# Rescheduling the compressed-attention transposes against the stick-breaking query/key panels, with a swap of their PSUM banks

A Trainium2 kernel in raw Bass, reviewed for correctness before it was run.

## The reference

~~~python
import math
import jax, jax.numpy as jnp
from jax import lax
import numpy as np
D_MODEL = 1024
BATCH = 1
SEQ = 512
DEPTH = 1
HEAD_DIM = 64
NSA_HEADS = 8
NSA_KV_HEADS = 2
NSA_GROUP = NSA_HEADS // NSA_KV_HEADS
SB_HEADS = 8
CMP_LEN = 32
CMP_STRIDE = 16
CMP_HIDDEN = 256
SEL_LEN = 64
SEL_TOPK = 4
WINDOW = 512
Q_BLOCK = 128
N_BUCKETS = 32
MAX_DISTANCE = 128
D_FF = 4 * D_MODEL
EPS = 1e-6
NEG = -1e30
FORCE_BONUS = 1e4
NSA_Q_W = NSA_HEADS * HEAD_DIM
NSA_KV_W = NSA_KV_HEADS * HEAD_DIM
SB_W = SB_HEADS * HEAD_DIM
SPLITS = (NSA_Q_W, 6 * NSA_KV_W, 3 * NSA_HEADS, 3 * SB_W, 2 * D_MODEL)
IN_COLS = sum(SPLITS)
kernel_name = 'hybrid_nsa_stickbreaking_block'
def rmsnorm(x, g):
    xf = x.astype(jnp.float32)
    y = xf * lax.rsqrt(jnp.mean(xf * xf, axis=-1, keepdims=True) + EPS)
    return y * g.astype(jnp.float32)
def t5_bucket(dist):
    n = jnp.maximum(dist, 0)
    max_exact = N_BUCKETS // 2
    nf = jnp.maximum(n, 1).astype(jnp.float32)
    large = max_exact + (jnp.log(nf / max_exact) / math.log(MAX_DISTANCE / max_exact)
                         * (N_BUCKETS - max_exact)).astype(jnp.int32)
    return jnp.where(n < max_exact, n, jnp.minimum(large, N_BUCKETS - 1))
def compress_blocks(kv, pe, w1, b1, w2):
    b, t, g, dh = kv.shape
    n_cmp = (t - CMP_LEN) // CMP_STRIDE + 1
    idx = np.arange(n_cmp)[:, None] * CMP_STRIDE + np.arange(CMP_LEN)[None, :]
    blocks = kv[:, idx] + pe[None, None, :, None, :]
    flat = blocks.transpose(0, 1, 3, 2, 4).reshape(b, n_cmp, g, CMP_LEN * dh)
    hid = jax.nn.gelu(flat @ w1 + b1)
    return hid @ w2
def nsa_attention(q, kv, gate_logits, rel_bias, cmp_k, cmp_v):
    b, t = q.shape[:2]
    g, hg, dh = NSA_KV_HEADS, NSA_GROUP, HEAD_DIM
    scale = dh ** -0.5
    qg = q.reshape(b, t, g, hg, dh)
    k_c, v_c, k_s, v_s, k_w, v_w = (kv[:, :, i] for i in range(6))
    tbl = rel_bias.reshape(N_BUCKETS, g, hg)
    pos = jnp.arange(t)
    kc = compress_blocks(k_c, *cmp_k)
    vc = compress_blocks(v_c, *cmp_v)
    n_cmp = kc.shape[1]
    c_start = np.arange(n_cmp) * CMP_STRIDE
    dist_c = pos[:, None] - jnp.asarray(c_start + CMP_LEN - 1)[None, :]
    valid_c = dist_c >= 0
    bias_c = jnp.moveaxis(tbl[t5_bucket(dist_c)], (2, 3), (0, 1))
    s_c = (jnp.einsum('btgjd,bcgd->bgjtc', qg, kc) * scale + bias_c).astype(jnp.float32)
    p_c = jax.nn.softmax(jnp.where(valid_c, s_c, NEG), axis=-1) * valid_c
    o_cmp = jnp.einsum('bgjtc,bcgd->btgjd', p_c, vc)
    n_sel = t // SEL_LEN
    s_start = np.arange(n_sel) * SEL_LEN
    overlap = ((c_start[:, None] < s_start[None, :] + SEL_LEN)
               & (c_start[:, None] + CMP_LEN > s_start[None, :])).astype(np.float32)
    imp = jnp.einsum('bgjtc,cn->bgtn', p_c, jnp.asarray(overlap))
    blk = jnp.arange(n_sel)[None, :]
    sel_ok = jnp.asarray(s_start)[None, :] <= pos[:, None]
    forced = (blk == (pos // SEL_LEN)[:, None]) | (blk == 0)
    score = jnp.where(forced, imp + FORCE_BONUS, jnp.where(sel_ok, imp, -FORCE_BONUS))
    _, sel_idx = lax.top_k(score, SEL_TOPK)
    ks_blk = k_s.reshape(b, n_sel, SEL_LEN, g, dh).transpose(0, 3, 1, 2, 4)
    vs_blk = v_s.reshape(b, n_sel, SEL_LEN, g, dh).transpose(0, 3, 1, 2, 4)
    gather = jax.vmap(jax.vmap(lambda arr, i: arr[i]))
    kw_pad = jnp.pad(k_w, ((0, 0), (WINDOW, 0), (0, 0), (0, 0)))
    vw_pad = jnp.pad(v_w, ((0, 0), (WINDOW, 0), (0, 0), (0, 0)))
    g_idx = jnp.arange(g)[None, :, None, None, None]
    offs = jnp.arange(SEL_LEN)
    def block(s0):
        tq = s0 + jnp.arange(Q_BLOCK)
        qb = lax.dynamic_slice_in_dim(qg, s0, Q_BLOCK, axis=1)
        ib = lax.dynamic_slice_in_dim(sel_idx, s0, Q_BLOCK, axis=2)
        kb = gather(ks_blk, ib)
        vb = gather(vs_blk, ib)
        kpos = ib[..., None] * SEL_LEN + offs
        dist_s = tq[:, None, None] - kpos
        valid_s = (dist_s >= 0)[:, :, None]
        bias_s = jnp.moveaxis(tbl[t5_bucket(dist_s), g_idx], -1, 2)
        s_s = (jnp.einsum('bqgjd,bgqkld->bgjqkl', qb, kb) * scale + bias_s).astype(jnp.float32)
        s_s = jnp.where(valid_s, s_s, NEG).reshape(b, g, hg, Q_BLOCK, SEL_TOPK * SEL_LEN)
        p_s = jax.nn.softmax(s_s, axis=-1)
        o_s = jnp.einsum('bgjqn,bgqnd->bqgjd', p_s,
                         vb.reshape(b, g, Q_BLOCK, SEL_TOPK * SEL_LEN, dh))
        kwb = lax.dynamic_slice_in_dim(kw_pad, s0, WINDOW + Q_BLOCK, axis=1)
        vwb = lax.dynamic_slice_in_dim(vw_pad, s0, WINDOW + Q_BLOCK, axis=1)
        kpos_w = s0 - WINDOW + jnp.arange(WINDOW + Q_BLOCK)
        dist_w = tq[:, None] - kpos_w[None, :]
        valid_w = (dist_w >= 0) & (dist_w < WINDOW) & (kpos_w >= 0)[None, :]
        bias_w = jnp.moveaxis(tbl[t5_bucket(dist_w)], (2, 3), (0, 1))
        s_w = (jnp.einsum('bqgjd,bkgd->bgjqk', qb, kwb) * scale + bias_w).astype(jnp.float32)
        p_w = jax.nn.softmax(jnp.where(valid_w, s_w, NEG), axis=-1)
        o_w = jnp.einsum('bgjqk,bkgd->bqgjd', p_w, vwb)
        return o_s, o_w
    o_sel, o_win = lax.map(block, jnp.arange(t // Q_BLOCK) * Q_BLOCK)
    o_sel = jnp.moveaxis(o_sel, 0, 1).reshape(b, t, g, hg, dh)
    o_win = jnp.moveaxis(o_win, 0, 1).reshape(b, t, g, hg, dh)
    gts = jax.nn.sigmoid(gate_logits).reshape(b, t, g, hg, 3)
    o = gts[..., 0:1] * o_cmp + gts[..., 1:2] * o_sel + gts[..., 2:3] * o_win
    return o.reshape(b, t, NSA_HEADS * dh)
def stick_breaking_attention(q, k, v):
    b, t, h, dh = q.shape
    scale = dh ** -0.5
    kpos = jnp.arange(t)
    def block(s0):
        qb = lax.dynamic_slice_in_dim(q, s0, Q_BLOCK, axis=1)
        z = jnp.einsum('bqhd,bkhd->bhqk', qb, k).astype(jnp.float32) * scale
        tq = s0 + jnp.arange(Q_BLOCK)
        causal = kpos[None, :] < tq[:, None]
        log_beta = jax.nn.log_sigmoid(z)
        log_keep = jnp.where(causal, log_beta - z, 0.0)
        later = lax.cumsum(log_keep, axis=3, reverse=True) - log_keep
        a = jnp.where(causal, jnp.exp(log_beta + later), 0.0)
        return jnp.einsum('bhqk,bkhd->bqhd', a, v)
    o = lax.map(block, jnp.arange(t // Q_BLOCK) * Q_BLOCK)
    return jnp.moveaxis(o, 0, 1).reshape(b, t, h * dh)
def setup_inputs(seed: int = 0) -> dict:
    key = jax.random.key(seed)
    ks = jax.random.split(key, 20)
    def nrm(k, shape, scale):
        return jax.random.normal(k, shape, jnp.float32) * scale
    flat_in = CMP_LEN * HEAD_DIM
    return {
        'x': nrm(ks[0], (BATCH, SEQ, D_MODEL), 1.0),
        'norm_attn': 1.0 + nrm(ks[1], (DEPTH, D_MODEL), 0.1),
        'w_in': nrm(ks[2], (DEPTH, D_MODEL, IN_COLS), D_MODEL ** -0.5),
        'rel_bias': nrm(ks[3], (N_BUCKETS, NSA_HEADS), 0.5),
        'cmp_k_pe': nrm(ks[4], (DEPTH, CMP_LEN, HEAD_DIM), 0.1),
        'cmp_k_w1': nrm(ks[5], (DEPTH, flat_in, CMP_HIDDEN), flat_in ** -0.5),
        'cmp_k_b1': nrm(ks[6], (DEPTH, CMP_HIDDEN), 0.02),
        'cmp_k_w2': nrm(ks[7], (DEPTH, CMP_HIDDEN, HEAD_DIM), CMP_HIDDEN ** -0.5),
        'cmp_v_pe': nrm(ks[8], (DEPTH, CMP_LEN, HEAD_DIM), 0.1),
        'cmp_v_w1': nrm(ks[9], (DEPTH, flat_in, CMP_HIDDEN), flat_in ** -0.5),
        'cmp_v_b1': nrm(ks[10], (DEPTH, CMP_HIDDEN), 0.02),
        'cmp_v_w2': nrm(ks[11], (DEPTH, CMP_HIDDEN, HEAD_DIM), CMP_HIDDEN ** -0.5),
        'w_up_nsa': nrm(ks[12], (DEPTH, NSA_Q_W, D_MODEL), NSA_Q_W ** -0.5),
        'w_up_sb': nrm(ks[13], (DEPTH, SB_W, D_MODEL), SB_W ** -0.5),
        'w_out': nrm(ks[14], (DEPTH, D_MODEL, D_MODEL), D_MODEL ** -0.5),
        'norm_mlp': 1.0 + nrm(ks[15], (DEPTH, D_MODEL), 0.1),
        'w_ff1': nrm(ks[16], (DEPTH, D_MODEL, D_FF), D_MODEL ** -0.5),
        'w_ff2': nrm(ks[17], (DEPTH, D_FF, D_MODEL), D_FF ** -0.5),
        'norm_final': 1.0 + nrm(ks[18], (D_MODEL,), 0.1),
    }
def reference(x, norm_attn, w_in, rel_bias, cmp_k_pe, cmp_k_w1, cmp_k_b1, cmp_k_w2,
              cmp_v_pe, cmp_v_w1, cmp_v_b1, cmp_v_w2, w_up_nsa, w_up_sb, w_out,
              norm_mlp, w_ff1, w_ff2, norm_final):
    b, t, _ = x.shape
    split_at = np.cumsum(SPLITS)[:-1].tolist()
    for layer in range(DEPTH):
        h = rmsnorm(x, norm_attn[layer])
        proj = h @ w_in[layer]
        q_n, kv_n, g_n, qkv_s, g_m = jnp.split(proj, split_at, axis=-1)
        o_nsa = nsa_attention(
            q_n.reshape(b, t, NSA_HEADS, HEAD_DIM),
            kv_n.reshape(b, t, 6, NSA_KV_HEADS, HEAD_DIM),
            g_n.reshape(b, t, NSA_HEADS, 3),
            rel_bias,
            (cmp_k_pe[layer], cmp_k_w1[layer], cmp_k_b1[layer], cmp_k_w2[layer]),
            (cmp_v_pe[layer], cmp_v_w1[layer], cmp_v_b1[layer], cmp_v_w2[layer]))
        qkv = qkv_s.reshape(b, t, 3, SB_HEADS, HEAD_DIM)
        o_sb = stick_breaking_attention(qkv[:, :, 0], qkv[:, :, 1], qkv[:, :, 2])
        merge = jax.nn.sigmoid(g_m.reshape(b, t, 2, D_MODEL))
        mixed = merge[:, :, 0] * (o_nsa @ w_up_nsa[layer]) + merge[:, :, 1] * (o_sb @ w_up_sb[layer])
        x = x + mixed @ w_out[layer]
        h = rmsnorm(x, norm_mlp[layer])
        x = x + jnp.square(jax.nn.relu(h @ w_ff1[layer])) @ w_ff2[layer]
    return rmsnorm(x, norm_final)
_drawn_inputs = setup_inputs
def setup_inputs(seed=0):
    import zlib
    import numpy as np
    out = dict(_drawn_inputs(seed))
    spreads = {}
    factors = {'cmp_k_pe': 24.838, 'cmp_k_b1': 64.0, 'cmp_v_pe': 3.828, 'cmp_v_b1': 8.0}
    for name, (base, spread) in spreads.items():
        noise = np.random.default_rng([zlib.crc32(name.encode()), seed]).standard_normal(out[name].shape)
        drawn = base * np.exp(spread * noise) if base else spread * noise
        out[name] = __import__('jax').numpy.asarray(drawn.astype(out[name].dtype))
    for name, factor in factors.items():
        out[name] = (out[name] * factor).astype(out[name].dtype)
    return out
~~~

## The kernel before

This version passed the check below.

Parts that the change does not touch are left out, as marked.

~~~python
import math
from contextlib import ExitStack
import numpy as np
import concourse.bass as bass
from concourse import mybir
F32 = mybir.dt.float32
F32R = mybir.dt.float32r
BF16 = mybir.dt.bfloat16
U32 = mybir.dt.uint32
ALU = mybir.AluOpType
ACT = mybir.ActivationFunctionType
AX = mybir.AxisListType
P = 128
T = 512
D = 1024
KT = D // P
RT = T // P
DH = 64
H = 8
G = 2
HG = H // G
PAIRS = 4
CL, CS = 32, 16
NC = (T - CL) // CS + 1
CM = 256
CI = CL * DH // P
NB = T // 64
TOPK = 4
BUCKETS = 32
FT = 4 * D // P
QF = 4
EPS = 1e-6
ALL = slice(0, P)
GROUP = [slice(0, DH), slice(DH, P)]
HALF = [slice(0, T // 2), slice(T // 2, T)]
BIG = 1e30
FORCE = 1e4
P_CK, P_CV, P_V, P_KS, P_KW, P_QN = 0, 1, 2, 4, 5, 6
P_SV, P_SQK, P_GM = 10, 14, 22
P_UP = P_GM + 16
P_OUT = P_UP + 8
P_FF = P_OUT + 8
FF_ORDER = [(1, 0), (1, 1), (2, 0), (1, 2), (2, 1), (1, 3), (2, 2), (2, 3)]
NPANEL = P_FF + 8 * len(FF_ORDER)
RING = 4
GM_IN_ATT = 12
GM_SB = 4
UNITS = PAIRS * 2 * G * RT
SB_BEFORE = [24] + [12] * 7
SB_BEHIND = [12] + [0] * 7
NS_PRODUCTS = [0, 0, 24] + [3, 2, 1, 4, 3, 2, 1, 4, 2, 2, 1, 4, 3, 2, 1, 4, 2, 2, 1, 4] * 3 + [0]
def bank_plan():
    order = [(("pan", 0), 0), (("pan", 1), 1), (("v", 0), 2), ("rms", 5), (("v", 1), 3), ("vec0", 6), ("vec1", 7),
             ("rcol", 4), ("gn", 7), (("pan", 4), 0), ("gnT", 3), (("pan", 5), 1), ("dt", 6),
             (("hid", 0), 5), (("pan", 6), 0), (("hid", 1), 6), (("pan", 7), 1),
             (("pan", 8), 0), ("kcvc", 7), (("pan", 9), 1)]
    sv = [(("sv", i), 2 + i % 2) for i in range(4)]
    cs = [(("cs", r), 4 + r % 2) for r in range(RT)]
    ct = [(("ct", r), 6 + r % 2) for r in range(RT)]
    order += [sv[0], sv[1], cs[0], sv[2], sv[3], cs[1]]
    for i in range(8):
        order.append((("pan", P_SQK + i), i % 2 + (4 if i >= 6 else 0)))
        if i in (0, 2, 4, 7):
            order.append(ct[i // 2])
        if i in (1, 3):
            order.append(cs[2 + i // 2])
    order += [(("z", h, i), 3 * (h % 2) + i) for h in range(H) for i in range(3)]
    order += [(("osb", p), 6) for p in range(PAIRS)]
    order += [(("gm", i), 6 if i > GM_SB and i % 2 == 0 else 7) for i in range(16)]
    order += [(("s", u), u % 3) for u in range(UNITS)]
    order += [(("t", u), 3 + u % 2) for u in range(UNITS)]
    order += [(("ons", p), 5) for p in range(PAIRS)]
    for n in range(KT):
        order += [(("up0", n), 2 * (n % 2)), (("up1", n), 2 * (n % 2) + 1)]
    order += [(("out", n), 4 + n % 2) for n in range(KT)]
    order += [("rms2", 6)]
    for s, (which, q) in enumerate(FF_ORDER):
        order += [(("ff", s, n), n % 4 if which == 1 else 4 + n % 2) for n in range(8 if s < 7 else 4)]
    order += [(("end", t, n), 4 * t + n) for t in range(2) for n in range(4)]
    order += [(("rms3", t), t) for t in range(2)]
    seen, use = {}, {}
    for name, b in order:
        assert name not in use, name
        use[name] = (b, seen.get(b, 0))
        seen[b] = seen.get(b, 0) + 1
    return use
USE = bank_plan()
def panel_product(p):
    if P_V <= p < P_V + 2:
        return "v", 1
    if P_SV <= p < P_SV + 4:
        return "sv", (p - P_SV) // 2 * 2 + 1
    if p < P_GM:
        return "pan", p
    if p < P_UP:
        return "gm", p - P_GM
    if p < P_OUT:
        return "up1", p - P_UP
    if p < P_FF:
        return "out", p - P_OUT
    return "ff", (p - P_FF) // 8, (p - P_FF) % 8
def ff_use(stage, n, q, i):
    b, use = USE[("ff", stage, n)]
    bq, per_q = USE[("ff", stage + 2, n)]
    bi, per_i = USE[("ff", stage, n + RING)]
    assert b == bq == bi
    return [b, use + (per_q - use) * q + (per_i - use) * i]
def unit(u):
    run, r = divmod(u, RT)
    p, bg = divmod(run, 2 * G)
    return p, bg // G, bg % G, r, run
def block_kernel(nc, xT, panels, w_gn, norms, rel_bias, pe, w1, b1, w2, onehot, cst, outT):
    with ExitStack() as ctx:
        top = [nc.sbuf_base + (-nc.sbuf_base) % 64]
        fence = ctx.enter_context(nc.sbuf_tensor("arena", [P, (nc.sbuf_usable_end - top[0] - 256) // 4], F32))
        limit = nc.sbuf_usable_end
        def place(name, shape, dt=F32, at=None):
            size = int(np.prod(shape[1:])) * (2 if dt == BF16 else 4)
            size += (-size) % 64
            start = top[0] if at is None else at
            if at is None:
                top[0] += size
            assert start + size <= limit, (name, start + size - limit)
            return nc.alloc_sbuf_tensor_at(name, shape, dt, offset=start)
        def sem(name):
            return ctx.enter_context(nc.semaphore(name))
        wraw = [place(f"wraw{i}", [P, 8, P]) for i in range(RING)]
        whi = place("whi", [P, RING, 8, P], F32R)
        wlo = place("wlo", [P, RING, 8, P], F32R)
        rstd_b = place("rstd_b", [P, T])
        tmp_at = top[0]
        tmp = place("tmp", [P, 2, T])
        ones = place("ones", [P, P])
        nrm = place("nrm", [P, 3, KT])
        epsc = place("epsc", [P, 1])
        onec = place("onec", [P, 1])
        after_kept = top[0]
        hh = place("hh", [P, KT, T], F32R)
        hl = place("hl", [P, KT, T], F32R)
        at_q = top[0]
        qn = [place(f"qn{g}", [P, PAIRS, T], F32R) for g in range(G)]
        kn_h = place("kn_h", [P, 2, T], F32R)
        kn_l = place("kn_l", [P, 2, T], F32R)
        at_sbq = top[0]
        sq_h = place("sq_h", [P, PAIRS, T], F32R)
        sq_l = place("sq_l", [P, PAIRS, T], F32R)
        at_sbk = top[0]
        sk_h = place("sk_h", [P, PAIRS, T], F32R)
        sk_l = place("sk_l", [P, PAIRS, T], F32R)
        at_sbv = top[0]
        sv = place("sv", [P, RT, H * DH])
        nv = place("nv", [P, RT, 2, P])
        at_g = top[0]
        hank = place("hank", [P, PAIRS, G, T])
        at_gm = top[0]
        gm = place("gm", [P, GM_IN_ATT, T])
        small = top[0]
        ident = place("ident", [P, P])
        tables = place("tables", [P, 2 * NB + 1 + NB])
# ... lines 160 to 166 left out
        blk_bf = place("blk_bf", [2 * NB, G, T], BF16)
        rcol = place("rcol", [P, RT])
        gate = place("gate", [P, RT, H, 3])
        dmat = place("dmat", [P, H, 56])
        kc = place("kc", [P, G, 2, 32], F32R)
# ... lines 172 to 213 left out
        KOFF = [0, T, 2 * T, T + 3 * P]
        KLEN = [T - P * k for k in range(RT)]
        SBW = 2 * T + 2 * P
# ... lines 217 to 220 left out
        ns = [place(f"ns{i}", [P, T], at=at_sbk + 2048 * i) for i in range(4)]
        pt = [place(f"pt{i}", [P, RT, T], at=at_sbk + 8192 + 8192 * i) for i in range(2)]
        gm2 = place("gm2", [P, 16 - GM_IN_ATT, T], at=at_g)
        mx = [place(f"mx{i}", [P, T], at=at_sbk + 16384 + 2048 * i) for i in range(4)]
# ... lines 225 to 231 left out
        bank = [ctx.enter_context(nc.psum_tensor(f"bank{i}", [P, T], F32)) for i in range(8)]
# ... lines 233 to 274 left out
        vf = nc.dram_tensor("bias_by_distance", [H, 2 * T], F32, kind="Internal").ap()
        def gate_tile(i):
            return gm[:, i, :] if i < GM_IN_ATT else gm2[:, i - GM_IN_ATT, :]
        SB_A = [(0, 0, T), (1, T, 2 * T), (2, 2 * T, SBW)]
# ... lines 279 to 355 left out
        def _(act):
            A = nc.scalar.activation
# ... lines 358 to 427 left out
            ps = result(act, "gnT")
            emptied(A(gate[:].rearrange("p r h b -> p (r h b)"), ps[:, 0:RT * 3 * H], ACT.Exp, scale=-1.0), "gnT")
            split(6)
            split(7)
# ... lines 432 to 578 left out
        def _(dve):
            V = nc.vector
# ... lines 581 to 604 left out
            ps = result(dve, "rcol")
            ins = V.tensor_copy(rcol[:], ps[:].rearrange("p (r t) -> p r t", r=RT)[:, :, 0])
            emptied(ins, "rcol")
            stored(dve, "rcol")
# ... lines 609 to 614 left out
            for i in range(2):
                values(("v", i), i, [nv[:, r].rearrange("p a b -> p (a b)") for r in range(RT)], 2 * P)
            ps = result(dve, "gn")
            ins = V.tensor_tensor(gsb[:], ps[0:3 * H, :], rstd_b[0:3 * H, :], ALU.mult)
# ... lines 619 to 652 left out
                ins = V.scalar_tensor_tensor(out=tmp[:, i % 2], in0=ps[:], scalar=scale, in1=rstd_b[:],
                                             op0=ALU.mult, op1=ALU.mult)
                emptied(ins, name)
                dve.wait_ge(t_hi, i + 1)
                for a, lo, hi in parts:
                    ins = V.tensor_tensor(lo, tmp[a, i % 2], hi.bitcast(F32), ALU.subtract)
                ins.then_inc(t_lo, 1)
            def evac_queries(j):
                evac(("pan", P_QN + j), -DH ** -0.5, *((GROUP[g], qn[g][GROUP[1 - g], j], qn[g][GROUP[g], j]) for g in range(G)))
            evac(("pan", P_KS), 1.0, (ALL, kn_l[:, 1], kn_h[:, 1]))
            evac(("pan", P_KW), 1.0, (ALL, kn_l[:, 0], kn_h[:, 0]))
            evac_queries(0)
            evac_queries(1)
            evac_queries(2)
            ps = result(dve, "kcvc")
            V.tensor_copy(kc32[:], ps[:, 0:2 * 32].rearrange("p (g c) -> p g c", g=G)).then_inc(kc_cp, 1)
            emptied(V.tensor_copy(vc[:], ps[:, 64:192].rearrange("p (g d) -> p g d", g=G)), "kcvc")
            evac_queries(3)
            dve.wait_ge(kc_split, 1)
            V.tensor_tensor(kc[:, :, 1], kc32[:], kc[:, :, 0].bitcast(F32), ALU.subtract).then_inc(kc_split, 1)
            def cmp_scores(r):
                dview = dmat[:, :, 30 + 8 * r - NC + 1:30 + 8 * r + 1][:, :, ::-1]
                if r:
                    dve.wait_ge(c_exp, r)
                ps = result(dve, ("cs", r))[:].rearrange("p (h a c) -> p h a c", h=H, a=2)
                V.tensor_tensor(c_t[:], ps[:, :, 0, 0:NC], dview, ALU.add).then_inc(c_bias, 1)
                dve.wait_ge(c_bias, r + 1)
                emptied(V.tensor_tensor(c_t[:], ps[:, :, 1, 0:NC], c_t[:], ALU.add), ("cs", r))
                stored(dve, ("cs", r))
                V.tensor_reduce(c_m[:, 0, :], c_t[:], AX.X, ALU.min).then_inc(c_min, 1)
                dve.wait_ge(c_min, r + 1)
                V.tensor_tensor(c_t[:], c_t[:], c_m[:, 0, :].unsqueeze(2).to_broadcast([P, H, NC]), ALU.subtract).then_inc(c_sub, 1)
            sel = [0]
            def step(ins):
                sel[0] += 1
                ins.then_inc(c_link, 1)
                dve.wait_ge(c_link, sel[0])
            def cmp_probs(r):
                dve.wait_ge(c_exp, r + 1)
                pr, pg = c_p[:, r % 2], c_g[:, r % 2]
                step(V.tensor_reduce(c_m[:, 1, :], pr[:, :, 0:NC], AX.X, ALU.add))
                step(V.reciprocal(c_m[:, 2, :], c_m[:, 1, :]))
                if r == 0:
                    step(V.tensor_scalar(c_m[:, 2, :], c_m[:, 2, :], rowvalid, None, ALU.mult))
                step(V.tensor_tensor(pr[:, :, 0:NC], pr[:, :, 0:NC], c_m[:, 2, :].unsqueeze(2).to_broadcast([P, H, NC]), ALU.mult))
                if r >= 2:
                    ct_read(r - 2)
                V.tensor_tensor(pg[:, :, 0:NC], pr[:, :, 0:NC], gate[:, r, :, 0].unsqueeze(2).to_broadcast([P, H, NC]), ALU.mult).then_inc(c_pready, 1)
                if r < 2:
                    return
                step(V.tensor_reduce(c_s[:, :, 1:1 + NC], pr.rearrange("p (g j) c -> p g c j", g=G)[:, :, 0:NC, :], AX.X, ALU.add))
                row = c_s[:].ap[0]
                win = bass.AP(c_s[:].tensor, c_s[:].offset, [list(row), [40, G], [4, NB], [1, 5]])
                step(V.tensor_reduce(c_i[:], win, AX.X, ALU.add))
                step(V.tensor_tensor(c_i[:], c_i[:], scoreadd[:, r - 2, :].unsqueeze(1).to_broadcast([P, G, NB]), ALU.add))
                for g in range(G):
                    step(V.max(c_8[:, g, :], c_i[:, g, :]))
                for g in range(G):
                    step(V.max_index(c_x[:, g, :], c_8[:, g, :], c_i[:, g, :]))
                step(V.tensor_copy(c_f[:], c_x[:]))
                for g in range(G):
                    step(V.tensor_tensor(c_e[:, g], iota8.unsqueeze(2).to_broadcast([P, NB, TOPK]),
                                         c_f[:, g, 0:TOPK].unsqueeze(1).to_broadcast([P, NB, TOPK]), ALU.is_equal))
                step(V.tensor_reduce(c_k[:], c_e[:], AX.X, ALU.max))
                V.tensor_scalar(c_k[:], c_k[:], -BIG, BIG, ALU.mult, ALU.add).then_inc(c_pready, 1)
            def ct_read(r):
                ps = result(dve, ("ct", r))
                ins = V.tensor_copy(pct[:, :, P * r:P * r + P], ps[:, 0:2 * P].rearrange("p (g t) -> p g t", g=G))
                if r >= 2:
                    ins = V.tensor_copy(maskT[:, r - 2, :], ps[0:2 * NB, 2 * P:3 * P])
                emptied(ins, ("ct", r))
            for t in (c_p, c_g, c_s):
                step(V.memset(t[:], 0.0))
            svd = [sv[:, r] for r in range(RT)]
            def sb_values(i):
                values(("sv", i), i % 2, [sv[:, r, 2 * P * (i // 2):2 * P * (i // 2) + 2 * P] for r in range(RT)], 2 * P)
            sb_values(0)
            sb_values(1)
            cmp_scores(0)
            sb_values(2)
            sb_values(3)
            cmp_probs(0)
            cmp_scores(1)
            for i in range(8):
                p, qk = divmod(i, 2)
                d_h, d_l = (sk_h, sk_l) if qk else (sq_h, sq_l)
                evac(("pan", P_SQK + i), 1.0 if qk else DH ** -0.5, (ALL, d_l[:, p], d_h[:, p]))
                if i == 1:
                    cmp_probs(1)
                    cmp_scores(2)
                if i == 3:
                    cmp_probs(2)
                    cmp_scores(3)
                if i == 5:
                    cmp_probs(3)
            for r in (2, 3):
                ct_read(r)
            def gate_logit(i):
                if i == GM_SB:
                    stick_pv_done(dve, H - 1)
                emptied(V.tensor_tensor(gate_tile(i), result(dve, ("gm", i))[:], rstd_b[:], ALU.mult), ("gm", i))
            def o_low(name, hi, lo, n):
                ps = result(dve, name)
                dve.wait_ge(o_hi, n + 1)
                emptied(V.tensor_tensor(lo, ps[:], hi.bitcast(F32), ALU.subtract), name)
            for h in range(H):
                w, b = ew[h % 2], 3 * (h % 2)
                if h >= 2:
                    stick_pv_done(dve, h - 2)
                for i, lo, hi in SB_A:
                    result(dve, ("z", h, i))
                    V.tensor_scalar(w[:, lo:hi], bank[b + i][:, 0:hi - lo], 40.0, None, ALU.min).then_inc(zc, 1)
                if h % 2 == 1 and h >= 3:
                    o_low(("osb", (h - 3) // 2), sq_h[:, (h - 3) // 2], sq_l[:, (h - 3) // 2], (h - 3) // 2)
                if h % 2 == 0 and h:
                    gate_logit(h // 2)
                for i, lo, hi in SB_A:
                    dve.wait_ge(zl, 3 * h + i + 1)
                    V.tensor_tensor(w[:, lo:hi], bank[b + i][:, 0:hi - lo], w[:, lo:hi], ALU.max).then_inc(zs, 1)
                if h == 0:
                    gate_logit(0)
                for i, lo, hi in SB_A:
                    dve.wait_ge(zh, 3 * h + i + 1)
                    V.tensor_tensor(sp_l[h % 2][:, lo:hi], w[:, lo:hi], sp_h[h % 2][:, lo:hi].bitcast(F32), ALU.subtract).then_inc(zlo, 1)
            gate_logit(GM_SB)
            o_low(("osb", PAIRS - 1), sq_h[:, PAIRS - 1], sq_l[:, PAIRS - 1], PAIRS - 1)
            for i in range(UNITS + 5):
                if i < UNITS:
                    p, br, g, r, run = unit(i)
                    n = P * (r + 1)
                    ps = result(dve, ("s", i))
                    if i % (UNITS // PAIRS) == 0:
                        dve.wait_ge(hank_in[p], 16)
                    if i >= 4:
                        result(dve, ("t", i - 4))
                    emptied(V.tensor_tensor_reduce(ns[i % 4][:, 0:n], ps[:, 0:n], hank[:, p, g, 0:n][:, ::-1], 1.0, 3.0e38,
                                                   ALU.add, ALU.min, nmin[:, i % 4:i % 4 + 1]), ("s", i))
                u = i - 1
                if 0 <= u < UNITS:
                    p, br, g, r, run = unit(u)
                    n = P * (r + 1)
                    dve.wait_ge(s_exp, u + 1)
                    V.reciprocal(rec[:, u % 4:u % 4 + 1], rsum[:, u % 4:u % 4 + 1]).then_inc(s_rec, 1)
                    dve.wait_ge(s_rec, u + 1)
                    V.tensor_scalar(ns[u % 4][:, 0:n], ns[u % 4][:, 0:n], rec[:, u % 4:u % 4 + 1],
                                    gate[:, r, g * HG + p, 2 - br:3 - br], ALU.mult, ALU.mult).then_inc(s_nrm, 1)
                if i % 10 == 3:
                    gate_logit(GM_SB + 1 + i // 10)
                if i >= 16 and i % 16 == 4:
                    p = i // 16 - 1
                    o_low(("ons", p), qn[0][:, p], qn[1][:, p], PAIRS + p)
            for i in range(GM_IN_ATT, 16):
                gate_logit(i)
            for n in range(KT):
                a, b = mx[2 * (n % 2)], mx[2 * (n % 2) + 1]
                dve.wait_ge(sig_done, 2 * n + 2)
                if n >= 2:
                    dve.wait_ge(m_lo, n - 1)
                for i, t in ((0, a), (1, b)):
                    ps = result(dve, (f"up{i}", n))
                    ins = V.tensor_tensor(t[:], ps[:], gate_tile(n + 8 * i), ALU.mult)
                    emptied(ins, (f"up{i}", n))
                stored(dve, ("up0", n))
                stored(dve, ("up1", n))
                V.tensor_tensor(a[:], a[:], b[:], ALU.add).then_inc(mxs, 1)
                dve.wait_ge(m_hi, n + 1)
                V.tensor_tensor(hl[:, n], a[:], hh[:, n].bitcast(F32), ALU.subtract).then_inc(m_lo, 1)
            dve.wait_ge(xres_in, 16)
            def add_sq(n, sq, acc, got, done):
                dve.wait_ge(got, n + 1)
                if n == 0:
                    V.tensor_copy(acc, sq).then_inc(done, 1)
                else:
                    dve.wait_ge(done, n)
                    V.tensor_tensor(acc, acc, sq, ALU.add).then_inc(done, 1)
            for n in range(KT):
                ps = result(dve, ("out", n))
                ins = V.tensor_tensor(x_res[:, n], ps[:], x_res[:, n], ALU.add)
                emptied(ins, ("out", n))
                add_sq(n, tmp[:, n % 2], mx[0][:], x_sq, x_ss)
                dve.wait_ge(h2hi, n + 1)
                V.scalar_tensor_tensor(out=h2l[:, n], in0=x_res[:, n], scalar=nrm[:, 1, n:n + 1], in1=h2h[:, n].bitcast(F32),
                                       op0=ALU.mult, op1=ALU.subtract).then_inc(h2lo, 1)
            dve.wait_ge(rs2, 1)
            def hidden_tile(name, n, nr, row, peeled=False):
                t = tmp[:, n % 2]
                ps = result(dve, name)
                if not (peeled and n < 2):
                    dve.wait_ge(r_lo, nr - 1)
                V.tensor_scalar(t, ps[:], 0.0, None, ALU.max).then_inc(r_pos, 1)
                dve.wait_ge(r_pos, nr + 1)
                emptied(V.tensor_tensor(t, ps[:], t, ALU.mult), name)
# ... lines 845 to 879 left out
        def _(pe_):
            M = nc.tensor.matmul
# ... lines 882 to 905 left out
                for i, name in enumerate(names):
                    if name is None:
                        continue
                    claim(pe_, name)
                    b = bank[USE[name][0]]
                    for a in range(2):
                        r = 2 * i + a
                        for k in range(KT):
                            lh, ll = hh[:, k, P * r:P * r + P], hl[:, k, P * r:P * r + P]
                            o = b[:, 2 * P * a:2 * P * a + 2 * P]
                            ins = three(o, lh, ll, whi[:, s:s + 2, k, :], wlo[:, s:s + 2, k, :], k == 0, k == KT - 1)
                    filled(ins, name)
            panel(0, ("pan", 0), hh, hl, ready=h_lo)
            panel(1, ("pan", 1), hh, hl)
            value_panels(P_V, [("v", 0)])
            b = claim(pe_, "rms")
            pe_.wait_ge(set_done, 4)
            pe_.wait_ge(sqs_done, KT)
            filled(M(b[:], ones[:], sqs[:], start=True, stop=True), "rms")
            value_panels(P_V, [None, ("v", 1)])
            pe_.wait_ge(table_in, 16 * 3)
            for i in range(2):
                b = claim(pe_, f"vec{i}")
                filled(M(b[0:H, :], relx[:], oneh[:, T * i:T * i + T], start=True, stop=True), f"vec{i}")
            b = claim(pe_, "rcol")
            pe_.wait_ge(rst, 1)
            for r in range(RT):
                ins = nc.tensor.transpose(b[:, P * r:P * r + P], rstd_b[:, P * r:P * r + P], ident[:])
            filled(ins, "rcol")
            b = claim(pe_, "gn")
            pe_.wait_ge(gn_split, 2)
            for k in range(KT):
                ins = three(b[0:3 * H, :], gn_h[:, k, :], gn_l[:, k, :], hh[:, k, :], hl[:, k, :], k == 0, k == KT - 1)
            filled(ins, "gn")
            panel(4, ("pan", 4), hh, hl)
            b = claim(pe_, "gnT")
            stored(pe_, "gn")
            for r in range(RT):
                ins = nc.tensor.transpose(b[:, 3 * H * r:3 * H * r + 3 * H], gsb[:, P * r:P * r + P], ident[0:3 * H, 0:3 * H])
            filled(ins, "gnT")
            panel(5, ("pan", 5), hh, hl)
            b = claim(pe_, "dt")
            pe_.wait_ge(dt_in, 16)
            for h in range(H):
                ins = nc.tensor.transpose(b[:, 56 * h:56 * h + 55], dts[:, h, :], ident[0:55, 0:55])
            filled(ins, "dt")
            def hidden(i):
                b = claim(pe_, ("hid", i))
                pe_.wait_ge(bm_done, 2 + 2 * (i + 1))
                pe_.wait_ge(cmp_in, 16 * 7)
                for m in range(2):
                    for c in range(CI):
                        ins = M(b[:, 64 * m:64 * m + G * NC], w1s[i][:, c, P * m:P * m + P], bm[i][:, c, :], start=(c == 0), stop=(c == CI - 1))
                filled(ins, ("hid", i))
            hidden(0)
            panel(6, ("pan", 6), hh, hl)
            hidden(1)
            panel(7, ("pan", 7), hh, hl)
            panel(8, ("pan", 8), hh, hl)
            b = claim(pe_, "kcvc")
            for i in range(2):
                stored(pe_, ("hid", i))
            for m in range(2):
                M(b[:, 0:64], w2k[:, m].rearrange("p a d -> p (a d)"), hidTk[:, m].rearrange("p g c -> p (g c)"),
                  start=(m == 0), stop=(m == 1))
            for g in range(G):
                for m in range(2):
                    ins = M(b[:, 64 + 64 * g:128 + 64 * g],
                            hidTv[:, m, g].rearrange("p j c -> p (j c)"), w2v[:, m, :],
                            start=(m == 0), stop=(m == 1))
            filled(ins, "kcvc")
            panel(9, ("pan", 9), hh, hl)
            def cmp_scores(r):
                pe_.wait_ge(kc_split, 2)
                pe_.wait_ge(t_lo, 6)
                b = claim(pe_, ("cs", r))
                for h in range(H):
                    g, j = divmod(h, HG)
                    ins = M(b[:, 64 * h:64 * h + 64], qn[g][:, j, P * r:P * r + P], kc[:, g].rearrange("p a c -> p (a c)"),
                            start=True, stop=True)
                filled(ins, ("cs", r))
            def cmp_transpose(r):
                b = claim(pe_, ("ct", r))
                pe_.wait_ge(c_pready, [1, 2, 4, 6][r])
                for g in range(G):
                    ins = nc.tensor.transpose(b[:, P * g:P * g + P], c_g[:, r % 2, HG * g:HG * g + HG, :].rearrange("p j c -> p (j c)"), ident[:])
                if r >= 2:
                    ins = nc.tensor.transpose(b[0:2 * NB, 2 * P:3 * P], c_k[:].rearrange("p g n -> p (g n)"), ident[:])
                filled(ins, ("ct", r))
            value_panels(P_SV, [("sv", 0), ("sv", 1)])
            cmp_scores(0)
            value_panels(P_SV + 2, [("sv", 2), ("sv", 3)])
            cmp_scores(1)
            for i in range(8):
                panel(P_SQK + i, ("pan", P_SQK + i), hh, hl)
                if i in (0, 2, 4, 7):
                    cmp_transpose(i // 2)
                if i in (1, 3):
                    cmp_scores(2 + i // 2)
            def gate_products(first, count):
                while count:
                    i, m = divmod(first, 24)
                    n = min(count, 24 - m)
                    panel(P_GM + i, ("gm", i), hh, hl, m, m + n)
                    first, count = first + n, count - n
            def logits(h):
                p, a = h // 2, slice(64 * (h % 2), 64 * (h % 2) + 64)
                b = 3 * (h % 2)
                for i in range(3):
                    claim(pe_, ("z", h, i))
                pe_.wait_ge(t_lo, 6 + 2 * p + 2)
                for k in (0, 1, 3, 2):
                    o = bank[b + KOFF[k] // T][:, KOFF[k] % T:KOFF[k] % T + KLEN[k]]
                    kk = slice(P * k, P * k + P)
                    three(o, sk_h[a, p, kk], sk_l[a, p, kk], sq_h[a, p, P * k:T], sq_l[a, p, P * k:T],
                          k != 3, False, skip_group_check=True)
                    ins = M(o[:, 0:P], ident_bf[:], diag_bf[:], start=False, stop=False, skip_group_check=True)
                    if k != 1:
                        filled(ins, ("z", h, KOFF[k] // T))
            def stick_sums(h):
                b = 3 * (h % 2)
                pe_.wait_ge(zlo, 3 * h + 3)
                for k in range(RT):
                    for j in range(k, RT):
                        c = KOFF[k] % T + P * (j - k)
                        o = bank[b + KOFF[k] // T][:, c:c + KLEN[j]]
                        w = negtri if j == k else negones
                        for part in (sp_l, sp_h):
                            ins = M(o, w[:], part[h % 2][:, KOFF[j]:KOFF[j] + KLEN[j]], start=False, stop=False, skip_group_check=True)
                ins.then_inc(c_acc, 1)
            def stick_pv(h):
                p, half = divmod(h, 2)
                for i in range(3):
                    stored(pe_, ("z", h, i))
                if half == 0:
                    claim(pe_, ("osb", p))
                o = bank[USE[("osb", p)][0]]
                for k in range(RT):
                    ins = M(o[64 * half:64 * half + 64, P * k:T], sv[:, k, DH * h:DH * h + DH],
                            ew[h % 2][:, KOFF[k]:KOFF[k] + KLEN[k]], start=(k == 0), stop=(k == RT - 1), skip_group_check=True)
                if half == 1:
                    filled(ins, ("osb", p))
                else:
                    ins.then_inc(pv_sb, 1)
            pe_.wait_ge(cast_done, 5)
            stored(pe_, ("sv", 2))
            stored(pe_, ("sv", 3))
            logits(0)
            gate_done = 0
            for h in range(H):
                gate_products(gate_done, SB_BEFORE[h])
                gate_done += SB_BEFORE[h]
                if h + 1 < H:
                    logits(h + 1)
                if h:
                    stick_pv(h - 1)
                gate_products(gate_done, SB_BEHIND[h])
                gate_done += SB_BEHIND[h]
                stick_sums(h)
            def scores(u):
                p, br, g, r, run = unit(u)
                a, n = slice(64 * g, 64 * g + 64), P * (r + 1)
                b = bank[USE[("s", u)][0]]
                claim(pe_, ("s", u))
                masked = br == 1 and r >= 2
                M(b[:, 0:n], qn[g][:, p, P * r:P * r + P], (kn_h, kd1)[g][:, br, 0:n], start=True, stop=False)
                ins = M(b[:, 0:n], qn[g][a, p, P * r:P * r + P], kn_l[a, br, 0:n], start=False, stop=not masked)
                if masked:
                    stored(pe_, ("ct", r))
                    ins = M(b[:, 0:n], maskT[:, r - 2, :], blk_bf[:, g, 0:n], start=False, stop=True)
                filled(ins, ("s", u))
            pe_.wait_ge(k_twice, 3)
            scores(0)
            scores(1)
            stick_pv(H - 1)
            def turn(u):
                p, br, g, r, run = unit(u)
                b = bank[USE[("t", u)][0]]
                claim(pe_, ("t", u))
                pe_.wait_ge(s_nrm, u + 1)
                for k in range(r + 1):
                    ins = nc.tensor.transpose(b[:, P * k:P * k + P], ns[u % 4][:, P * k:P * k + P], ident[:])
                filled(ins, ("t", u))
            def sparse_pv(run):
                p, bg = divmod(run, 2 * G)
                br, g = divmod(bg, G)
                o = bank[USE[("ons", p)][0]]
                if bg == 0:
                    claim(pe_, ("ons", p))
                    stored(pe_, ("ct", RT - 2))
                    stored(pe_, ("ct", RT - 1))
                    for gg in range(G):
                        a = slice(32 * p, 32 * p + 32)
                        M(o[64 * gg:64 * gg + 64, :], vc[a, gg, :], pct[a, gg, :], start=True, stop=False, skip_group_check=True)
                stored(pe_, ("t", RT * run + RT - 2))
                stored(pe_, ("t", RT * run + RT - 1))
                for k in range(RT):
                    ins = M(o[64 * g:64 * g + 64, P * k:T], nv[:, k, 1 - br, 64 * g:64 * g + 64], pt[run % 2][:, k, P * k:T],
                            start=False, stop=(k == RT - 1), skip_group_check=True)
                if bg == 2 * G - 1:
                    filled(ins, ("ons", p))
# ... lines 1107 to 1191 left out
def kernel(**inputs):
# ... lines 1193 to 1195 left out
    w_in = a["w_in"][0]
    order = np.concatenate([np.arange(64) + 64 * h for j in range(PAIRS) for h in (j, j + HG)])
    kv = 512
    def cols(m):
# ... lines 1200 to 1204 left out
    gates = w_in[:, 512 + 768 + 24 + 1536:]
    up = np.stack([a["w_up_nsa"][0][order], a["w_up_sb"][0]])
    up = up.reshape(2, PAIRS, P, KT, P).transpose(3, 2, 0, 1, 4).reshape(KT, P, KT * P)
    ff1 = cols(a["w_ff1"][0])
    ff2 = [cols(a["w_ff2"][0][D * q:D * q + D]) for q in range(QF)]
    parts = [cols(kvc(0)), cols(kvc(1)), cols(kvc(3)), cols(kvc(5)), cols(kvc(2)), cols(kvc(4)),
             cols(w_in[:, 0:512][:, order]), cols(sb[:, 1024:1536])]
    for p in range(PAIRS):
        parts += [cols(sb[:, P * p:P * p + P]), cols(sb[:, 512 + P * p:512 + P * p + P])]
    parts += [cols(gates), up, cols(a["w_out"][0])]
    for which, q in FF_ORDER:
        parts.append(ff1[8 * q:8 * q + 8] if which == 1 else ff2[q])
    panels = np.concatenate(parts)
    assert panels.shape == (NPANEL, P, KT * P), panels.shape
# ... lines 1219 to 1231 left out
    args = [nc.dram_tensor(k, v.shape, mybir.dt.from_np(v.dtype), kind="ExternalInput").ap() for k, v in arrays.items()]
    args.append(nc.dram_tensor("out_0_dram", (P, KT, T), F32, kind="ExternalOutput").ap())
# ... lines 1234 to 1238 left out
~~~

## The change

The four transposes of the gated compressed probabilities are placed after query/key panels 0, 2, 5 and 7, so that TensorE has one more panel of work before it needs the third tile's selection mask. Their two PSUM banks are exchanged, so that the first merge-gate product on bank 7 follows tile 2 and only the first stick-breaking output on bank 6 follows tile 3. VectorE reads tile 2's transpose after panel 6 instead of after the whole loop, which frees bank 7 earlier.

~~~diff
--- before.py
+++ after.py
@@ -48,21 +48,22 @@
 UNITS = PAIRS * 2 * G * RT
 SB_BEFORE = [24] + [12] * 7
 SB_BEHIND = [12] + [0] * 7
 NS_PRODUCTS = [0, 0, 24] + [3, 2, 1, 4, 3, 2, 1, 4, 2, 2, 1, 4, 3, 2, 1, 4, 2, 2, 1, 4] * 3 + [0]
+CMP_TRANSPOSE = [0, 2, 5, 7]
 def bank_plan():
     order = [(("pan", 0), 0), (("pan", 1), 1), (("v", 0), 2), ("rms", 5), (("v", 1), 3), ("vec0", 6), ("vec1", 7),
              ("rcol", 4), ("gn", 7), (("pan", 4), 0), ("gnT", 3), (("pan", 5), 1), ("dt", 6),
              (("hid", 0), 5), (("pan", 6), 0), (("hid", 1), 6), (("pan", 7), 1),
              (("pan", 8), 0), ("kcvc", 7), (("pan", 9), 1)]
     sv = [(("sv", i), 2 + i % 2) for i in range(4)]
     cs = [(("cs", r), 4 + r % 2) for r in range(RT)]
-    ct = [(("ct", r), 6 + r % 2) for r in range(RT)]
+    ct = [(("ct", r), 7 - r % 2) for r in range(RT)]
     order += [sv[0], sv[1], cs[0], sv[2], sv[3], cs[1]]
     for i in range(8):
         order.append((("pan", P_SQK + i), i % 2 + (4 if i >= 6 else 0)))
-        if i in (0, 2, 4, 7):
-            order.append(ct[i // 2])
+        if i in CMP_TRANSPOSE:
+            order.append(ct[CMP_TRANSPOSE.index(i)])
         if i in (1, 3):
             order.append(cs[2 + i // 2])
     order += [(("z", h, i), 3 * (h % 2) + i) for h in range(H) for i in range(3)]
     order += [(("osb", p), 6) for p in range(PAIRS)]
@@ -744,10 +745,11 @@
                     cmp_probs(2)
                     cmp_scores(3)
                 if i == 5:
                     cmp_probs(3)
-            for r in (2, 3):
-                ct_read(r)
+                if i == 6:
+                    ct_read(2)
+            ct_read(3)
             def gate_logit(i):
                 if i == GM_SB:
                     stick_pv_done(dve, H - 1)
                 emptied(V.tensor_tensor(gate_tile(i), result(dve, ("gm", i))[:], rstd_b[:], ALU.mult), ("gm", i))
@@ -997,10 +999,10 @@
             value_panels(P_SV + 2, [("sv", 2), ("sv", 3)])
             cmp_scores(1)
             for i in range(8):
                 panel(P_SQK + i, ("pan", P_SQK + i), hh, hl)
-                if i in (0, 2, 4, 7):
-                    cmp_transpose(i // 2)
+                if i in CMP_TRANSPOSE:
+                    cmp_transpose(CMP_TRANSPOSE.index(i))
                 if i in (1, 3):
                     cmp_scores(2 + i // 2)
             def gate_products(first, count):
                 while count:
~~~

## The check

The check is the build for the chip, then a run in the instruction-level simulator with its race detector on. The run must end, and the outputs must be finite and agree with the reference within bounds. The ways it can end:

A. it passes
B. a data race: two accesses to the same memory (SBUF, PSUM or DRAM) that nothing orders, a PSUM bank conflict among them
C. a semaphore race: a wait that different increments can meet, or an increment or clear that is not ordered with a wait and can change what the wait sees
D. deadlock or hang: instructions wait on each other for ever, whether the build finds the cycle, the simulator stops, or the run times out
E. NaN or inf turns up in an output or on the way
F. wrong values: finite, but they differ from the reference by more than the check allows
G. a read of memory that was never written or still holds another tile's data, or an access out of bounds
H. the build refuses the kernel: no space, an operand or instruction that the hardware rules do not allow, or a check of the builder such as low-precision accumulation
I. the chip stops the program with an error

## The review, before the run

**Bank plan.** The bank swap gives these orders:
- Bank 7 is now `vec1, gn, kcvc, ct0, ct2, gm0…`.
- Bank 6 is now `vec0, dt, hid1, ct1, ct3, osb0…`.

`bank_plan` and the PE loop both use `CMP_TRANSPOSE`, so plan order and claim order agree. `kcvc` is emptied by VectorE long before `ct0`. `hid1` has been waited for with `stored(pe_, ("hid", i))`. Every consumer goes through `USE`, including the `stored(pe_, ("ct", …))` waits in `scores` and `sparse_pv`. Safe.

**Deadlock.**
- `ct2` on bank 7 needs `ct_read(0)`, which is inside `cmp_probs(2)`, after the evacuation of panel 3. PE has passed panel 5 by then, and nothing VectorE needs before that point lies behind `ct2`.
- `ct3` on bank 6 needs `ct_read(1)`, inside `cmp_probs(3)` after panel 5.
- `ct_read(2)` after panel 6 needs `ct2`, which PE issues before panel 6.
- `gm0` needs `ct_read(2)` and `osb0` needs `ct_read(3)`.

No cycle.

**`c_pready`.** All increments come from VectorE: one each for tiles 0 and 1, two each for tiles 2 and 3. The waits `[1, 2, 4, 6]` match.

**`c_g`, two buffers by `r % 2`.** `cmp_probs(2)` rewrites `c_g[:, 0]` after `ct_read(0)`, which waits for transpose 0. `cmp_probs(3)` rewrites `c_g[:, 1]` after `ct_read(1)`, which waits for transpose 1. Both are ordered by an explicit read of the transposed result. Safe.

**`c_k`, one buffer.** This is the place that deserves the least trust.
- Tile 2 writes it in `cmp_probs(2)`: `V.tensor_reduce(c_k[:], c_e[:], …)`, then the `tensor_scalar` that raises `c_pready` to 4.
- PE reads it in `cmp_transpose(2)`: `nc.tensor.transpose(b[0:2 * NB, 2 * P:3 * P], c_k[:]…)`.
- Tile 3 overwrites the whole of it in `cmp_probs(3)`.

No explicit wait protects that overwrite. `ct_read(r - 2)` there is `ct_read(1)`, which proves only transpose 1. `c_exp >= 4` comes from ScalarE's exponentials of scores 3, which PE filled after panel 3.

Before the change, PE ran panel 4, transpose 2, panel 5. VectorE ran `evac` of panel 5 and then `cmp_probs(3)`. The `result` wait for panel 5 therefore also covered transpose 2, because matmuls complete in program order (the Trainium skill, "TensorE: Matmul & The Clock Gate").

With `CMP_TRANSPOSE = [0, 2, 5, 7]`, PE runs panel 5 first and transpose 2 second. The panel 5 semaphore fires on a matmul ahead of the transpose, so it no longer covers the read. `evac`'s wait on `t_hi` concerns ScalarE's split of the same panel. The first VectorE wait that proves transpose 2 is panel 6's `result` (or `ct_read(2)`), and both follow `cmp_probs(3)`.

So PE's read of `c_k` and VectorE's next write of `c_k` are unordered. In time the read probably comes first, since `cmp_probs(3)` has a dozen linked steps before it touches `c_k`. Values may come out right, but a detector that follows ordering rather than luck should report it. A second `c_k` buffer, or `ct_read(2)` moved ahead of the `c_k` write in `cmp_probs(3)`, would restore the order.

**`pct` and `maskT`.** Tile 2's columns are now written one panel earlier. Their placement is in lines not shown. `pct` columns 0–255 were already written during this loop, so an overlay with live data is unlikely.

**PSUM accumulation and numerics.** Transposes, shapes and start flags are unchanged. Tile 3 on bank 6 is emptied before `osb0` claims it. `gm0` starts after `ct2` is emptied. No arithmetic changes.

**Build.** No new allocation or operand form. The plan's `assert name not in use` still holds, with four distinct `ct` names.

Chances: A 0.13, B 0.80, C 0.01, D 0.02, E 0.005, F 0.02, G 0.01, H 0.005, I 0.00.

Forecast: B

## The result

The version failed with a data race.

~~~text
RaceCondition: Single-core race (core 0)
WRITE(c_k_114) without proper synchronization with prior op READ(c_k_114) which is PE instruction #776, but this WRITE is only synchronized with PE instructions through #773.
Prior Instruction I-3962 :  PE Matmult out=[dt.float32@bank7_set+256:[[512, 16], [1, 128]]] in=[dt.float32@ident_75_set:[[128, 128], [1, 128]], dt.float32@c_k_114_set:[[16, 128], [1, 16]]] start_tensor_calc=True stop_tensor_calc=True is_transpose=True tile_size=(128, 32) tile_position=(0, 0)  update:S[bank7_full]++1
Current Instruction I-1902 : DVE TensorReduce wait:S[cmp_links]>=37 out=[dt.float32@c_k_114_set:[[16, 128], [1, 16]]] in=[dt.float32@c_e_113_set:[[64, 128], [4, 16], [1, 4]]] op=AluOpType.max axis=AxisListType.X  update:S[cmp_links]++1
~~~

## The repair

A later version passed the same check. Against the failing version:

~~~diff
--- before.py
+++ after.py
@@ -739,21 +739,20 @@
                 d_h, d_l = (sk_h, sk_l) if qk else (sq_h, sq_l)
                 evac(("pan", P_SQK + i), 1.0 if qk else DH ** -0.5, (ALL, d_l[:, p], d_h[:, p]))
                 if i == 1:
                     cmp_probs(1)
                     cmp_scores(2)
                 if i == 3:
                     cmp_probs(2)
                     cmp_scores(3)
                 if i == 5:
+                    ct_read(2)
                     cmp_probs(3)
-                if i == 6:
-                    ct_read(2)
             ct_read(3)
             def gate_logit(i):
                 if i == GM_SB:
                     stick_pv_done(dve, H - 1)
                 emptied(V.tensor_tensor(gate_tile(i), result(dve, ("gm", i))[:], rstd_b[:], ALU.mult), ("gm", i))
             def o_low(name, hi, lo, n):
                 ps = result(dve, name)
                 dve.wait_ge(o_hi, n + 1)
                 emptied(V.tensor_tensor(lo, ps[:], hi.bitcast(F32), ALU.subtract), name)
~~~

## Why

The two accesses are on `c_k`, which has one buffer for tiles 2 and 3.

**The reader.** The tool's prior instruction is a PE transpose of `c_k` into `bank7_set+256`. Column 256 is `2 * P`, and the new plan line `7 - r % 2` puts tile 2 on bank 7 and tile 3 on bank 6. So it is the last transpose in `cmp_transpose(2)`, the one that increments `bank7_full`.

**The writer.** It is a VectorE `TensorReduce` with `op=AluOpType.max` that waits for `S[cmp_links]>=37`. The calls to `step` up to that point are:
- The three memsets give 3.
- `cmp_probs(0)` adds four, giving 7, and `cmp_probs(1)` adds three, giving 10.
- `cmp_probs(2)` adds three, then eleven from the `c_s` reduction to the `c_k` reduction, giving 24.
- `cmp_probs(3)` adds three, then ten before its `c_k` reduction, giving 37.

The writer is therefore tile 3's `step(V.tensor_reduce(c_k[:], c_e[:], AX.X, ALU.max))`.

**What VectorE knew by then.** Just before `cmp_probs(3)` it evacuated stick-breaking panel 5. With `CMP_TRANSPOSE = [0, 2, 5, 7]`, PE issues that panel first and `cmp_transpose(2)` afterwards. That call emits three transposes, two of `c_g` and one of `c_k`. The message has the read at #776 and synchronization through #773. The gap of three fits #773 being the last matmul of panel 5, if waits are not numbered.

Inside `cmp_probs(3)` no other wait helps. `ct_read(r - 2)` is `ct_read(1)`, which proves an earlier transpose on bank 6. `c_exp` follows scores filled after panel 3.

In the version before, transposes ran after panels 0, 2, 4 and 7. The third came ahead of panel 5, so panel 5's `result` also proved that `c_k` had been read. The ordering was a side effect of issue order, and changing 4 to 5 removed it.

**The repair.** It adds `ct_read(2)` in front of `cmp_probs(3)` under `if i == 5`. `ct_read(2)` calls `result(dve, ("ct", 2))`. The body of `result` is not printed, but the read's own update is `bank7_full`, raised by the `c_k` transpose itself. VectorE now waits for that transpose before it starts `cmp_probs(3)`, so every later write of `c_k` comes after the read. This is a real order and not a silenced check.

It adds no cycle. PE's transpose 2 needs `c_pready` at 4 and bank 7 emptied by `ct_read(0)`, and both happen in `cmp_probs(2)`, earlier in VectorE's order.

The deleted `if i == 6:` and `ct_read(2)` are the other half of the move, since each transpose is to be emptied once.

**What did not cause it.** The bank exchange only explains why the message says bank 7. Moving `ct_read(2)` from after the loop to panel 6 did not cause it either, since both places come after `cmp_probs(3)`. Putting the third entry back to 4 or giving `c_k` two buffers should also cure it; not run.

**Not settled.** Whether the values would have been wrong, and what the added VectorE wait costs, are not shown.

## On a chip

The chip has nothing that orders PE's read and VectorE's write here; the Trainium skill's architecture overview calls unsynchronised access to the same memory by two engines a real hazard. By the code, PE's waits for transpose 2 are met by `cmp_probs(2)`, before VectorE comes to evacuate panel 5, and VectorE then still has that evacuation and thirteen linked steps to run, so the read would probably win. If it lost, tile 2's selection mask would be built wholly or partly from tile 3's values and give wrong results; no chip run is shown.

## The review in hindsight

The review named the race, the buffer and both instructions. The step that decided it was "The panel 5 semaphore fires on a matmul ahead of the transpose, so it no longer covers the read." It came from asking, for a single-buffered tile, which wait proves the previous read, and then comparing PE's issue order before and after the change.

It also kept likely timing apart from ordering: it expected the values could come out right and still forecast a report. Its second suggestion, `ct_read(2)` ahead of the `c_k` write, is in substance the repair, which places the call just before `cmp_probs(3)`. No real flaw shows. Its "a dozen linked steps" is thirteen when counted.

## What to carry to other kernels

When an instruction is moved within one engine's stream, list every wait on other engines whose increment used to come after it in that stream. On TensorE, whose matmuls complete in program order, a wait on a later matmul's increment silently covers the reads of the matmuls before it, and moving a read past that matmul drops the cover. Check single-buffered tiles first: for each rewrite, name the wait that proves the last read of the old contents. Neighbours with two buffers and an explicit read of the result can be safe while the single-buffered one is not.
